# A change to a kernel

A Trainium2 kernel in Tile. Each change is traced through the code before it is run; then its result is given, and at the end why.

## The inputs

From the reference program:

~~~python
D_MODEL = 1024
BATCH = 1
SEQ = 2048
DEPTH = 1
HEAD_DIM = 64
N_HEADS = D_MODEL // HEAD_DIM
N_SB_HEADS = N_HEADS // 2
N_CA_HEADS = N_HEADS - N_SB_HEADS
D_SB = N_SB_HEADS * HEAD_DIM
D_CA = N_CA_HEADS * HEAD_DIM
D_IN = 3 * D_SB + 3 * D_CA
D_FF = 4 * D_MODEL
CHUNK = 64
LEFT_CHUNKS = 8
BAND = (LEFT_CHUNKS + 1) * CHUNK
REL_CLIP = 128
N_REL = 2 * REL_CLIP + 1
Q_BLOCK = 128
EPS = 1e-6
NEG_INF = -1e30
kernel_name = "hybrid_stickbreak_chunkrel_adaln_encoder"
_drawn_inputs = setup_inputs
def setup_inputs(seed: int = 0) -> dict:
    key = jax.random.key(seed)
    ks = jax.random.split(key, 16)
    f32 = jnp.float32
    x = jax.random.normal(ks[0], (BATCH, SEQ, D_MODEL), f32)
    c = jax.random.normal(ks[1], (BATCH, D_MODEL), f32)
    g_norm1 = 1.0 + 0.01 * jax.random.normal(ks[2], (DEPTH, D_MODEL), f32)
    w_in = jax.random.normal(ks[3], (DEPTH, D_MODEL, D_IN), f32) * D_MODEL ** -0.5
    g_q = 1.0 + 0.01 * jax.random.normal(ks[4], (DEPTH, HEAD_DIM), f32)
    g_k = 1.0 + 0.01 * jax.random.normal(ks[5], (DEPTH, HEAD_DIM), f32)
    rel_bias = 0.1 * jax.random.normal(ks[6], (DEPTH, N_CA_HEADS, N_REL), f32)
    w_o = jax.random.normal(ks[7], (DEPTH, D_MODEL, D_MODEL), f32) * D_MODEL ** -0.5
    g_norm2 = 1.0 + 0.01 * jax.random.normal(ks[8], (DEPTH, D_MODEL), f32)
    w1 = jax.random.normal(ks[9], (DEPTH, D_MODEL, D_FF), f32) * D_MODEL ** -0.5
    w2 = jax.random.normal(ks[10], (DEPTH, D_FF, D_MODEL), f32) * D_FF ** -0.5
    w_ada = jax.random.normal(ks[11], (DEPTH, D_MODEL, 6 * D_MODEL), f32) * (0.5 * D_MODEL ** -0.5)
    b_ada = 0.01 * jax.random.normal(ks[12], (DEPTH, 6 * D_MODEL), f32)
    return {"x": x, "c": c, "g_norm1": g_norm1, "w_in": w_in, "g_q": g_q, "g_k": g_k,
            "rel_bias": rel_bias, "w_o": w_o, "g_norm2": g_norm2, "w1": w1, "w2": w2,
            "w_ada": w_ada, "b_ada": b_ada}
def setup_inputs(seed=0):
    import zlib
    import numpy as np
    out = dict(_drawn_inputs(seed))
    spreads = {}
    factors = {'g_norm1': 8.0, 'g_q': 8.0, 'g_k': 8.0, 'rel_bias': 8.0, 'g_norm2': 8.0, 'b_ada': 3.443}
    for name, (base, spread) in spreads.items():
        noise = np.random.default_rng([zlib.crc32(name.encode()), seed]).standard_normal(out[name].shape)
        drawn = base * np.exp(spread * noise) if base else spread * noise
        out[name] = __import__('jax').numpy.asarray(drawn.astype(out[name].dtype))
    for name, factor in factors.items():
        out[name] = (out[name] * factor).astype(out[name].dtype)
    return out
~~~

## The kernel

This version passes the check below. Parts that the changes do not touch are left out, as marked.

~~~python
from contextlib import ExitStack
from itertools import product
import concourse.bass as bass
import concourse.tile as tile
from concourse import mybir
from concourse.masks import make_identity
from concourse._compat import with_exitstack
F32 = mybir.dt.float32
F32R = mybir.dt.float32r
BF16 = mybir.dt.bfloat16
AF = mybir.ActivationFunctionType
ALU = mybir.AluOpType
AX = mybir.AxisListType
PSUM = bass.MemoryType.PSUM
DRAM = bass.MemoryType.DRAM
P = 128
S = 2048
D = 1024
HD = 64
NH = 8
DFF = 4096
KT = D // P
TB = 512
NTB = S // TB
CW = 256
# ... lines 26 to 28 left out
    def __init__(self, tc, eng):
        self.tc, self.eng = tc, eng
# ... lines 31 to 34 left out
    def __init__(self, *homes):
        self.homes = list(homes)
    def tile(self, shape, dtype, tag, name):
        pl, tag, bufs = self.homes.pop(0)
        self.homes.append((pl, tag, bufs))
        return pl.tile(shape, dtype, tag=tag, name=name, bufs=bufs)
class Later:
    def __init__(self):
        self.jobs = []
    def add(self, ticks, job):
        self.jobs.append([ticks, job])
# ... lines 46 to 56 left out
def encoder_kernel(ctx, tc, xT, c, g1, g2, w_in, w_rest, gqk, bias, w_o, w1, w2, w_ada, b_ada, out):
    nc = tc.nc
    act, dve, pool, sp = nc.scalar, nc.vector, nc.gpsimd, nc.sync
# ... lines 60 to 62 left out
    cpool = ctx.enter_context(tc.tile_pool(name="cpool", bufs=1))
    dram = ctx.enter_context(tc.tile_pool(name="dram", bufs=1, space=DRAM))
    rp = ctx.enter_context(tc.tile_pool(name="rp", bufs=2))
    rows = {}
    ring = ctx.enter_context(tc.tile_pool(name="ring", bufs=3))
    padr = ctx.enter_context(tc.tile_pool(name="padr", bufs=1, side="right"))
    padr.tile([P, 56], F32, tag="pad", name="padr")
    pz = ctx.enter_context(tc.tile_pool(name="pz", bufs=4, space=PSUM))
# ... lines 71 to 74 left out
    def scratch(name, shape, *counts):
        return {i: dram.tile(shape, F32, name=name + "_".join(map(str, i))) for i in product(*map(range, counts))}
# ... lines 77 to 80 left out
    scr_x = scratch("scr_x", [P, TB], NTB, KT)
# ... lines 82 to 98 left out
    mod = cpool.tile([P, 6 * KT], F32, name="mod")
# ... lines 100 to 106 left out
    later = Later()
    def split(hi, lo, src, lo_eng=None):
        act.copy(hi, src)
        (lo_eng or dve).tensor_tensor(lo, src, hi.bitcast(F32), op=ALU.subtract)
# ... lines 111 to 117 left out
    def norm_sums(pl, src, tg, eng=None, square=None):
        acc = pl.tile([P, TB], F32, tag="nsa", name=f"nsa{tg}")
# ... lines 120 to 129 left out
        pv = pp.tile([P, TB], F32, tag="ps", name=f"pv{tg}")
# ... lines 131 to 146 left out
    def norm_rstd(pl, pp, acc, tg, meanwhile=None):
# ... lines 148 to 151 left out
    def norm_spread(pp, dg, tg):
        pr = pp.tile([P, TB], F32, tag="ps", name=f"pr{tg}")
# ... lines 154 to 163 left out
    def mm3(ps, st_hi, st_lo, mv_hi, mv_lo, first, last, more=False):
        pe.matmul(ps, st_hi, mv_hi, start=first, stop=False, skip_group_check=more)
        pe.matmul(ps, st_hi, mv_lo, start=False, stop=False, skip_group_check=more)
        pe.matmul(ps, st_lo, mv_hi, start=False, stop=last, skip_group_check=more)
    def store_qk(kind, ca, ps, st, pair, tb, g=None):
# ... lines 169 to 173 left out
        at = (ca, tb, pair)
# ... lines 175 to 179 left out
    def load_residual(g, n, pl):
        xr = temp(f"xr{g}_{n}") if drain else pl.tile([P, TB], F32, tag="xr", name=f"xr{g}_{n}")
# ... lines 182 to 184 left out
    WT = 9
    pa, er = ctx.enter_context(ExitStack()), ctx.enter_context(ExitStack())
    if True:
        xp = er.enter_context(tc.tile_pool(name="xp", bufs=KT + 2, side="right"))
        adaw = er.enter_context(tc.tile_pool(name="adaw", bufs=4, side="right"))
        hp = er.enter_context(tc.tile_pool(name="hp", bufs=1, side="right"))
        np_ = pa.enter_context(tc.tile_pool(name="np_", bufs=2))
# ... lines 192 to 212 left out
        raws, wts, free = {}, {}, [WT]
        def load_raw(key, m, q=None):
            p = key[1]
            if p < 4:
                raws[key, 0] = ring.tile([P, KT, CW], F32, tag="r8", name=f"wr{key[0]}_{p}")
                src = w_in[p]
            else:
                raws[key, m] = ring.tile([P, KT // 2, TB], F32, tag="r8", name=f"wr{key[0]}_{p}_{m}")
                src = w_rest[p // 2 - 2][:, m * KT // 2 : (m + 1) * KT // 2, :]
# ... lines 222 to 227 left out
        def weight_parts(key, m):
# ... lines 229 to 231 left out
            if p < 4:
                src = raws[key, 0][:, 2 * m : 2 * m + 2, :]
                hi, lo = (four(w)[:, :, l, :] for l in range(2))
            else:
                src = raws[key, m // 4][:, m % 4, :]
# ... lines 237 to 258 left out
        def project(key, tb, ht, last):
# ... lines 260 to 264 left out
                    ps = pp.tile([P, TB], F32, tag="ps", name=f"pq{nm}_{n}")
# ... lines 266 to 280 left out
            for tt in range(4):
                ps = pp.tile([P, TB], F32, tag="ps", name=f"pt{nm}_{tt}")
# ... lines 283 to 291 left out
                if kind == 2:
# ... lines 293 to 296 left out
                    for hf, sv in enumerate(svs):
                        half = ps[:, hf * CW : (hf + 1) * CW].rearrange("p (h d) -> p h d", d=HD)
# ... lines 299 to 324 left out
                        pt = pq.tile([P, TB], F32, tag="ps", name=f"px{nm}_{n}")
# ... lines 326 to 353 left out
        loads = [(key, m) for key in keys for m in range(1 if key[1] < 4 else 2)]
# ... lines 355 to 358 left out
        def load_x(tb, q=None):
            xts[tb] = []
            for k in range(KT):
                xt = xp.tile([P, TB], F32, tag="xt", name=f"xt{tb}_{k}")
                (q or sp).dma_start(xt, xT[k * P : (k + 1) * P, tb * TB : (tb + 1) * TB])
                xts[tb].append(xt)
        def start_norm(tb, wait, more):
            tg = f"a{tb}"
            acc = norm_sums(np_, lambda k: xts[tb][k], tg)
            def second():
# ... lines 369 to 374 left out
            norms.add(wait, second)
# ... lines 376 to 383 left out
        whole = {}
        def h_tile(tb):
            if tb % 2:
                return [hxp.tile([P, 2, TB], F32R, tag="hx", name=f"ht{tb}_{k}") for k in range(KT)]
            whole[tb] = hp.tile([P, KT, 2, TB], F32R, tag="hp", name=f"ht{tb}")
# ... lines 389 to 393 left out
        idle = pq.tile([P, TB], F32, tag="ps", name="idle")
# ... lines 395 to 402 left out
        def load_first(k):
            if k % 2 == 0:
                wraw.append(ring.tile([P, 2, 3, CW], F32, tag="r8", name=f"wf{k}"))
# ... lines 406 to 414 left out
        acc = norm_sums(
# ... lines 416 to 443 left out
        pss = [b.tile([P, TB], F32, tag="ps", name=f"pq{p}_3_{n}") for b, (p, n) in zip((pp, pp, pq) * 2, product(first, range(2)))]
# ... lines 445 to 490 left out
        sp = osp
# ... lines 492 to 496 left out
        todo = [(1.5, lambda j=j: ada(j)) for j in range(2 * KT, 6 * KT)]
# ... lines 498 to 529 left out
        def run_job(n):
            nonlocal credit
            key, t = jobs[n][:2], jobs[n][2]
            last = n + 1 == len(jobs) or jobs[n + 1][:2] != key
# ... lines 534 to 537 left out
            bank = project(key, t, hts[t], last)
# ... lines 539 to 554 left out
        for _, job in todo:
# ... lines 556 to 561 left out
    if True:
# ... lines 563 to 565 left out
        ppo = ctx.enter_context(tc.tile_pool(name="ppo", bufs=2, space=PSUM))
        ab = (ppo, "acc", 2)
        ldq = osp
        sp = nc.sync
# ... lines 570 to 593 left out
        def finish(u):
# ... lines 595 to 603 left out
            def add():
                pool.tensor_tensor(o[rows, :], o[rows, :], tmp[rows, :], op=ALU.add)
                if u.h % 2:
                    wait(6 if u.g == 3 else 2, lambda: keep(u, o))
            soon.append(add)
        def wait(steps, job):
            soon.append(job if steps == 1 else lambda: wait(steps - 1, job))
        def keep(u, o):
# ... lines 612 to 618 left out
        class Unit:
            def __init__(self, h, g, first, last):
                self.h, self.g, self.first, self.last = h, g, first, last
                self.nm = f"{self.ca}_{h}_{g}"
                self.ws = []
                self.wt = {}
            def transposes(self, j):
                kb, q0, q1 = self.blocks[j]
                nm = f"{self.nm}_{kb}"
                wt = pz.tile([P, TB], F32, tag="z", name=f"wt{nm}")
# ... lines 629 to 631 left out
            def parts(self, j):
                kb, q0, q1 = self.blocks[j]
                nm = f"{self.nm}_{kb}"
                wt = self.wt[j]
# ... lines 636 to 640 left out
            def values(self, j):
                if j == 0 and self.first:
                    pend["acc"] = ppo.tile([P, TB], F32, tag="acc", name=f"acc{self.nm}")
                self.acc = pend["acc"]
                wh, wl, cols, kb = self.wt.pop(j)
                end = self.last and j == len(self.blocks) - 1
# ... lines 647 to 650 left out
        class SB(Unit):
            ca = 0
            def __init__(self, h, g, c):
                self.c = c
                super().__init__(h, g, c == g, c == NTB - 1)
                self.nm += f"_{c}"
                self.diag = c == g
                self.weight = 0.7 if self.diag else 1.0
                self.blocks = [(kb, 0, kb + 1 if self.diag else 4) for kb in (3, 2, 1, 0)]
            def load(self):
                if self.first:
                    pend["q"] = load_q(0, self.h, self.g)
                    pend["last"] = [None] * 4
                self.q = pend["q"]
                self.carry = pend["last"]
                self.k = self.shared("k", lambda: load_k(0, self.h, self.c, 1, f"{self.g}_{self.c}"))
# ... lines 667 to 680 left out
            def soft1(self, qi):
# ... lines 682 to 690 left out
                op, begin = (ALU.max, masked[:, :n]) if self.diag else (ALU.add, zero.to_broadcast([P, n]))
# ... lines 692 to 702 left out
        class CA(Unit):
            ca = 1
            def __init__(self, h, g):
                super().__init__(h, g, True, True)
                self.weight = 0.9 * (1 if g < NTB - 1 else 0.75)
                self.nk = min(2 * TB, S - g * TB)
                order = [3] + [kb for kb in (4, 2, 1, 0, 5, 6, 7) if kb < self.nk // P]
                self.blocks = [(kb, max(0, kb - 4), min(4, kb + 1)) for kb in order]
            def load(self):
                h, g, nk = self.h, self.g, self.nk
                self.q = load_q(1, h, g)
                if g == 3:
                    k, self.bt = pend["ca"]
                    self.k = k[:, TB:]
                    return
                self.k = load_k(1, h, g, nk // TB, f"{g}")
                self.bt = op.tile([P, WIN], F32, tag="bias", name=f"bias{h}_{g}", bufs=2)
                n = min(WIN, nk)
                sp.dma_start(self.bt[:, :n], scr_b[h,][:, :n])
                pend["ca"] = self.k, self.bt
# ... lines 723 to 785 left out
        class Filler:
            def __init__(self, make, *x):
                self.tiles, self.ws, self.loaders = [], [], []
                self.gen = make(self, *x)
                self.src = next(self.gen)
            def fetch(self, n):
                while len(self.tiles) < n:
                    pl = (hx2, hxp, hxp)[turn[0] % 3]
                    turn[0] += 1
                    for k in range(len(self.tiles), len(self.tiles) + KT // 2):
                        t = pl.tile([P, 2, TB], F32R, tag="hx", name=f"fx{turn[0]}_{k}")
                        sp.dma_start(t.bitcast(F32), self.src(k))
                        self.tiles.append(t)
# ... lines 799 to 802 left out
            def load(self):
                if self.loaders:
                    self.ws.append(self.loaders.pop(0)())
# ... lines 806 to 813 left out
        def fill_qkv(self, tb, ht, pieces):
# ... lines 815 to 828 left out
            def loads(piece):
                if piece not in wide:
                    return [lambda i=i: narrow_load(piece, i) for i in range(2)]
                halves = [(0, 1), (1, 1), (2, 1), (3, 1), (4, 2), (6, 2)]
                if piece != wide[0]:
                    halves = [(0, 2), (2, 1), (3, 1), (4, 1), (5, 1), (6, 2)]
                return [lambda k=k, n=n: wide_load(piece, k, n) for k, n in halves]
            parts = [{} for _ in pieces]
            banks = [(n, j) for n, piece in enumerate(pieces) for j in range(4 if piece in wide else 2)]
            plan = {}
            for n, piece in enumerate(pieces[1:], 1):
                at, old = banks.index((n, 0)) - 1, pieces[n - 1]
# ... lines 841 to 854 left out
            for at, (n, j) in enumerate(banks):
                piece, w = pieces[n], parts[n]
                last = at + 1 == len(banks) or not banks[at + 1][1]
                nm = f"f{tb}_{piece}_{j}"
                ps = dense.tile([P, TB], F32, tag="ps", name=f"p{nm}")
# ... lines 860 to 872 left out
                def keep():
# ... lines 874 to 876 left out
                    else:
# ... lines 878 to 881 left out
                        for hf, sv in enumerate(svs):
                            half = ps[:, hf * CW : (hf + 1) * CW].rearrange("p (h d) -> p h d", d=HD)
# ... lines 884 to 892 left out
        def outproj(self, g):
            def load(n):
                w = ring.tile([P, 2, KT, P], F32R, tag="r8", name=f"ow{g}_{n}")
                sp.dma_start(w.bitcast(F32), scr_wo[n,])
                return w
# ... lines 898 to 914 left out
                ps = dense.tile([P, TB], F32, tag="ps", name=f"po{g}_{n}")
# ... lines 916 to 922 left out
        def finish_row(g, n, ps, xr):
# ... lines 924 to 934 left out
            def add(sq):
                pool.tensor_tensor(rows[g], rows[g], sq, op=ALU.add)
                if n == KT - 1:
                    later.add(3, second)
            def second():
# ... lines 940 to 944 left out
            def spread(y):
                dg = norm_diagonal(op, y, f"m{g}")
                later.add(2, lambda: third(dg))
            def third(dg):
                pr = dense.tile([P, TB], F32, tag="ps", name=f"prm{g}")
# ... lines 950 to 956 left out
        STEPS = 4
# ... lines 958 to 995 left out
        def load(u):
            need = (10,) if u.ca else (2, 3, 0, 1) + ((4,) if u.g == 0 else ())
            if u.g < 2:
                while not all((p, u.g) in have for p in need):
                    for job in soon:
                        job()
                    soon.clear()
                    force(filler[0])
            u.load()
# ... lines 1005 to 1008 left out
        for u in units[:AHEAD]:
            load(u)
        for _ in range(2):
            filler[0].load()
        run_job(len(jobs) - 1)
        units[0].scores(0)
        later.flush()
# ... lines 1016 to 1027 left out
        pool.affine_select(
            out=masked, in_=masked, pattern=[[-1, TB]], base=0, channel_multiplier=1, compare_op=ALU.is_ge, fill=0.0,
        )
        ldq = sp
        steps = [(u, st) for u in units for st in range(STEPS)]
        turns = {STEPS * n: 4 if u.ca else 8 for n, u in enumerate(units) if n and u.ca != units[n - 1].ca}
        for i in range(len(steps) + LAG):
            if i % STEPS == 0:
                if i // STEPS + AHEAD < len(units):
                    load(units[i // STEPS + AHEAD])
# ... lines 1038 to 1040 left out
            front, fs = steps[i] if i < len(steps) else (None, 0)
            back, bs = steps[i - LAG] if i >= LAG else (None, 0)
# ... lines 1043 to 1053 left out
                first.pop(0)()
            for j in js:
                back.parts(j)
                late.append((back, j))
            if front is not None:
                front.soft2(fs)
            for job in done:
                job()
            while len(late) > AVLAG:
                value(*late.pop(0))
            if i + 1 < len(steps):
                u, st = steps[i + 1]
                u.scores(st)
            fill(front.weight if front else 0.6, turns.get(i, 0))
            later.tick()
        for u, j in late:
            value(u, j)
        while soon:
            soon.pop(0)()
        later.flush()
    sp = osp
    drain.append(True)
    ph.close()
# ... lines 1077 to 1082 stand in the diff
    if True:
        opp = pm.enter_context(tc.tile_pool(name="opp", bufs=8, side="right"))
        tp = pm.enter_context(tc.tile_pool(name="tp", bufs=7, side="right"))
        spare = pm.enter_context(tc.tile_pool(name="spare", bufs=1, side="right"))
        accp = pm.enter_context(tc.tile_pool(name="accp", bufs=12, side="right"))
        hop = {k: pm.enter_context(tc.tile_pool(name=f"hop{k}", bufs=1, side="right")) for k in range(2)}
        np2 = pm.enter_context(tc.tile_pool(name="np2", bufs=2, side="right"))
        pp = Banks(zb, zb, ab, db, zb, zb, ab, db)
        def operand(src, nm, eng=None, dst=None):
            o = opp.tile([P, 2, TB], F32R, tag="op", name=f"op{nm}") if dst is None else dst
            split(o[:, 0, :], o[:, 1, :], src, eng)
            return o
        homes = [ring, ring, spare, ring]
        def raw_pair(shape, dtype, name):
            homes.append(homes.pop(0))
            return homes[-1].tile(shape, dtype, tag="r8", name=name)
        def column_sum(eng, out, a, b, op):
            eng.tensor_tensor(out, a, b, op=op)
            return out
        def temp(nm):
            return tp.tile([P, TB], F32, tag="t", name=f"t{nm}")
        def kept(nm):
            return accp.tile([P, TB], F32, tag="c", name=f"c{nm}")
        def bank(nm):
            return pp.tile([P, TB], F32, tag="ps", name=f"ps{nm}")
        steps, jobs = [], {}
        def at(n, job):
            jobs.setdefault(n, []).append(job)
        hops = {}
        def norm2(tb, step):
            acc = rp.tile([P, TB], F32, tag="r", name=f"r{tb}")
            xs = {}
            def load(k):
                xs[k] = temp(f"xn{tb}_{k}")
                sp.dma_start(xs[k], scr_x[tb, k])
            def add(k):
                x = xs.pop(k)
                act.activation(x if k else acc, x, AF.Square)
                if k:
                    dve.tensor_tensor(acc, acc, x, op=ALU.add)
            def second():
                dg = norm_rstd(np2, pp, acc, f"m{tb}")
                def third():
                    pr = bank(f"r{tb}")
                    for i in range(4):
                        pe.matmul(pr[:, i * P : (i + 1) * P], ones, dg[:, i, :], start=True, stop=True)
                    dve.tensor_copy(acc, pr)
                    rows[tb] = acc
                later.add(3, third)
            for k in range(KT):
                at(step + k, lambda k=k: load(k))
                at(step + k + 4, lambda k=k: add(k))
            at(step + KT + 4, lambda: later.add(2, second))
        def right_blocks(mb, k, home):
            y = {}
            tiles = [(nm, 2 * mb + tb, k + HK * kk) for nm, tb, kk in (("11", 1, 0), ("12", 0, 0), ("21", 1, 1), ("22", 0, 1))]
            def load():
                for nm, tb, kk in tiles:
                    y[nm] = home(f"y{mb}_{k}_{nm}")
                    sp.dma_start(y[nm], scr_x[tb, kk])
            def high(i, nm):
                hops[i, k] = hop[k].tile([P, 2, TB], F32R, tag=f"h{i}_{k}", name=f"h{mb}_{i}_{k}")
                act.copy(hops[i, k][:, 0, :], y[nm])
            def low(i, nm):
                dve.tensor_tensor(hops[i, k][:, 1, :], y[nm], hops[i, k][:, 0, :].bitcast(F32), op=ALU.subtract)
            def less(nm, a, b):
                column_sum(dve, y[nm], y[a], y[b], ALU.subtract)
            def scale():
                for nm, tb, kk in tiles:
                    dve.tensor_tensor(y[nm], y[nm], rows[tb], op=ALU.mult)
                    act.activation(
                        y[nm], y[nm], AF.Identity, scale=aff[:, 1, kk : kk + 1], bias=mod[:, 3 * KT + kk : 3 * KT + kk + 1]
                    )
                high(1, "11")
                high(3, "22")
                high(2, "21")
            def mixed():
                low(1, "11")
# ... lines 1161 to 1175 left out
            return load, scale, mixed, rest
        class Step:
            tiles = frees = 1
            def prepare(self):
                pass
            def run(self):
                pass
        class First(Step):
            pair = {}
            def __init__(self, mb, j, i):
                self.mb, self.j, self.i, self.nm = mb, j, i, f"{mb}_{j}_{i}"
                if mb and j == 0 and i in PRODUCTS[:2]:
                    self.tiles = self.frees = 0
            def prepare(self, home=None):
                if (home is None) != (self.tiles > 0):
                    return
                d, j, i = self.fetch(), self.j, self.i
                src = {1: d["11"], 2: d["12"], 4: d["22"]}.get(i)
                self.w = operand(d["S", i] if src is None else src, f"w{self.nm}", dst=home)
            def load(self):
                d, j = First.pair.setdefault((self.mb, self.j), {}), self.j
                if not d:
                    t = raw_pair([P, 2, KT, P], F32, f"w1_{self.mb}_{j}")
                    for s in range(2):
                        d[s] = t[:, s]
                        sp.dma_start(d[s], w1[2 * j + s])
                return d
            def fetch(self):
                d = self.load()
                if "11" not in d:
                    self.sums(d)
                return d
            def sums(self, d):
                for s in range(2):
                    d[f"{s + 1}1"] = d[s][:, 0:HK, :].rearrange("p k f -> p (k f)")
                    d[f"{s + 1}2"] = d[s][:, HK:KT, :].rearrange("p k f -> p (k f)")
                s1, s2, s4 = (temp(f"s{self.nm}_{n}") for n in (0, 1, 3))
                s3 = d["21"]
                column_sum(pool, s1, d["21"], d["22"], ALU.add)
                column_sum(pool, s2, s1, d["11"], ALU.subtract)
                column_sum(pool, s3, d["11"], d["21"], ALU.subtract)
                column_sum(pool, s4, d["12"], s2, ALU.subtract)
                d["S", 5], d["S", 6], d["S", 7], d["S", 3] = s1, s2, s3, s4
            def run(self):
                d, i, nm = First.pair[self.mb, self.j], self.i, self.nm
                home = {2: 1, 4: 7}.get(i, i)
# ... lines 1222 to 1224 left out
                for k in range(HK):
                    ks = slice(k * P, (k + 1) * P)
                    h = hops[i, k]
                    first, last = home == i and k == 0, k == HK - 1
# ... lines 1229 to 1232 left out
                if i == 6:
                    column_sum(dve, d["u"], ps, d["u"], ALU.add)
                if i == 5:
                    d["v"] = column_sum(dve, kept(f"v{nm}"), ps, d["u"], ALU.add)
                if i == 7:
                    d["c22"] = self.hidden(column_sum(dve, kept(f"x{nm}"), ps, d["v"], ALU.add), 3)
                if i == 2:
                    d["c11"] = kept(f"y{nm}")
# ... lines 1241 to 1243 left out
                    later.add(2, lambda: self.keep(1, c11))
                if i == 3:
                    c12 = self.hidden(column_sum(dve, d["v"], ps, d["v"], ALU.add))
                    def rest():
                        t1 = column_sum(dve, kept(f"a{nm}"), c12, d["c11"], ALU.subtract)
                        self.keep(5, t1)
                        d["t2"] = column_sum(dve, kept(f"b{nm}"), d["c22"], t1, ALU.subtract)
                        self.keep(6, d["t2"])
                        self.keep(7, column_sum(dve, c12, d["c22"], c12, ALU.subtract))
                    later.add(2, rest)
                if i == 4:
                    c21 = self.hidden(column_sum(dve, d["u"], ps, d["u"], ALU.add), 2)
                    def end():
                        self.keep(4, column_sum(dve, kept(f"e{nm}"), c21, d["t2"], ALU.subtract))
                        del First.pair[self.mb, self.j]
                    later.add(2, end)
            def hidden(self, c, i=None):
                act.activation(c, c, AF.Relu)
                act.activation(c, c, AF.Square)
                if i:
                    later.add(2, lambda: self.keep(i, c))
                return c
            def keep(self, i, src):
                sp.dma_start(scr_hid[self.mb, i, self.j // 2][:, self.j % 2, :], src)
        def second_sums(j, step):
            t = []
            def load():
                t.append(raw_pair([P, 2, 2, TB], F32, f"w2s_{j}"))
                for s in range(2):
                    sp.dma_start(t[0][:, s].rearrange("p r n -> p (r n)"), w2[2 * j + s])
            def out(i, dst, a, b, op):
                tile = {nm: t[0][:, s, r, :] for nm, s, r in (("11", 0, 0), ("21", 0, 1), ("12", 1, 0), ("22", 1, 1))}
                column_sum(dve, tile[dst], tile[a], tile[b], op)
                sp.dma_start(scr_s[i - 1 if i < 7 else 0, j // 2][:, j % 2, :], tile[dst])
            at(step - (6 if j else 0), load)
            sums = ((5, "22", "21", "22", ALU.add), (7, "21", "11", "21", ALU.subtract))
            sums += ((6, "11", "22", "11", ALU.subtract), (3, "12", "12", "11", ALU.subtract))
            for n, x in enumerate(sums):
                at(step + n + (0 if j else 4), lambda x=x: out(*x))
        class Second(Step):
            tiles = frees = 2
            banks, raws, whole = {}, {}, {}
            def __init__(self, mb, i, j):
                self.mb, self.i, self.j, self.nm = mb, i, j, f"{mb}_{i}_{j}"
            def load(self):
                mb, i, j = self.mb, self.i, self.j
                t = raw_pair([P, 2, 2, TB], F32, f"hw{self.nm}")
                h, w = t[:, 0], t[:, 1]
                sp.dma_start(h, scr_hid[mb, i, j // 2])
                if i in (1, 2, 4):
                    r, s = {1: (0, 0), 2: (0, 1), 4: (1, 1)}[i]
                    for q in range(2):
                        sp.dma_start(w[:, q, :], w2[2 * (j + q) + s][:, r * TB : (r + 1) * TB])
                else:
                    sp.dma_start(w, scr_s[i - 1 if i < 7 else 0, j // 2])
                Second.raws[mb, i, j // 2] = h, w
            def prepare(self):
                mb, i, j = self.mb, self.i, self.j
                h, w = Second.raws[mb, i, j // 2]
                self.h = operand(h[:, j % 2, :], f"h{self.nm}")
                self.w = operand(w[:, j % 2, :], f"v{self.nm}")
            def run(self):
# ... lines 1306 to 1316 stand in the diff
                        Second.banks[i][n], self.w[:, 0, ns], self.w[:, 1, ns], self.h[:, 0, :], self.h[:, 1, :],
                        j == 0, j == NP - 1,
                    )
# ... lines 1320 to 1354 stand in the diff
                self.g, self.n = g, n
                self.tiles = 0 if at else KT
                self.frees = KT if at == KT - 1 else 0
            def fetch(self, *ks):
                for k in range(*ks):
                    m = Mixed.parts[k] = opp.tile([P, 2, TB], F32R, tag="op", name=f"opm{self.g}_{k}")
                    sp.dma_start(m.bitcast(F32), scr_m[self.g, k])
            def load(self):
                g, n = self.g, self.n
                self.w = resident.pop(n, None)
                if self.w is None:
                    self.w = ring.tile([P, 2, KT, P], F32R, tag="r8", name=f"wo{g}_{n}")
                    sp.dma_start(self.w.bitcast(F32), scr_wo[n,])
            def load_row(self):
                g, n = self.g, self.n
                self.xr = kept(f"xr{g}_{n}")
                sp.dma_start(self.xr, xT[n * P : (n + 1) * P, g * TB : (g + 1) * TB])
            def run(self):
                g, n = self.g, self.n
                w = self.w
                ps = bank(f"o{g}_{n}")
                for k in range(KT):
                    m = Mixed.parts[k]
                    mm3(ps, w[:, 0, k, :], w[:, 1, k, :], m[:, 0, :], m[:, 1, :], k == 0, k == KT - 1)
                self.then()
                residual(g, n, ps, self.xr)
                later.add(2, stores.pop())
        LEFT = 3
        steps += [Mixed(0, (KT - LEFT + n) % KT, n) for n in range(KT)]
        for n in range(KT):
            steps[n].then = lambda n=n: (
                steps[n + LEFT].load() if n + LEFT < KT else steps[KT].fetch() if n + LEFT == KT else None
            )
# ... lines 1388 to 1413 stand in the diff
                blocks[k][n]()
        left = filler.pop(0)
        def row():
            while force(left) is False:
                pass
            while len(stores) > 2:
                stores.pop(0)()
            return force(left)
        steps[0].fetch(0, KT // 2)
        row()
        row()
        some(0, 0)
        steps[0].fetch(KT // 2, KT - 2)
        row()
        some(0, 1)
        steps[0].fetch(KT - 2, KT)
        row()
        some(0, 2)
        some(1, 0)
        while row() is not None:
            pass
        while stores:
            stores.pop(0)()
        hx.close()
        hop.update({k: pm.enter_context(tc.tile_pool(name=f"hop{k}", bufs=1)) for k in (2, 3)})
        for n in set(resident) - set(range(KT - LEFT, KT)):
            del resident[n]
        for m in range(LEFT):
            steps[m].load()
        pieces = ((0, 3), (1, 1)), ((1, 2), (2, 0)), ((1, 3), (2, 1)), ((2, 2), (3, 0)), ((2, 3), (3, 1)), ((3, 2),), ((3, 3),)
        for n, now in enumerate(pieces):
            for k, m in now:
                at(n, lambda k=k, m=m: some(k, m))
        ready, used = KT, 0
        ahead = iter(steps[1:])
        nxt = next(ahead)
        for n, s in enumerate(steps):
            while nxt is not None and ready - used + nxt.tiles <= 8:
                nxt.prepare()
                ready += nxt.tiles
                nxt = next(ahead, None)
            for m in (0, 1) if n == 0 else (n + 1,):
                if m < KT:
                    steps[m].load_row()
            if n == KT - 1:
                firsts = spare.tile([P, 2, 2, TB], F32R, tag="r8", name="opr")
                for m in range(2):
                    steps[KT + m].prepare(firsts[:, m])
            for job in jobs.get(n, ()):
                job()
            s.run()
            used += s.frees
            later.tick()
def _lay_out(i):
# ... lines 1468 to 1470 left out
    return {
# ... lines 1472 to 1481 left out
        "w2": i["w2"][0].reshape(DFF // P, P, D),
# ... lines 1483 to 1501 left out
~~~

## The check

Each version is built for the chip and then run in the instruction-level simulator with its race detector on. The run must end, and the outputs must be finite and agree with the reference within bounds. A version can fail by a data race, a semaphore race, a deadlock, NaN or inf, wrong values, a read of memory that it has not written, or a refusal by the build. The simulator fills memory that was never written with NaN and refuses most reads of bytes that still belong to an earlier tile. Tile gives a tile its slot at its first write; tiles of one tag take their slots in the order in which the code first writes them, while other ready work may be reordered; a deadlock over slots is found when the kernel is built.

## Change 1, to the kernel above

~~~diff
--- before.py
+++ after.py
@@ -1077,6 +1077,12 @@
     NP = DFF // P // 2
     HK = KT // 2
     PRODUCTS = (1, 6, 5, 7, 2, 3, 4)
+    PLAIN = (1, 6, 5, 7)
+    OUTER = (1, 5, 6, 3, 7, 2, 4)
+    HOME = {1: 1, 2: 1, 5: 5, 3: 5, 6: 6, 7: 6, 4: 6}
+    HP = NP // 2
+    CN = TB // 2
+    scr_t = {(i, pr): dram.tile([P, HP, CN], F32, name=f"scr_t{i}_{pr}") for i in (2, 3, 4) for pr in (3, 5, 6, 7)}
     scr_hid = scratch("scr_hid", [P, 2, TB], 2, 8, NP // 2)
     scr_s = scratch("scr_s", [P, 2, TB], 7, NP // 2)
     pm = ctx.enter_context(ExitStack())
@@ -1306,11 +1312,6 @@
                 mb, i, j = self.mb, self.i, self.j
                 if j == 0:
                     Second.banks[i] = [bank(f"{self.nm}_{n}") for n in range(HK)]
-                if i not in (1, 6, 5):
-                    if j == NP // 2 - 1:
-                        self.load_base()
-                    if NP // 2 + 2 < j <= NP // 2 + 2 + HK:
-                        self.base(j - NP // 2 - 3)
                 for n in range(HK):
                     ns = slice(n * P, (n + 1) * P)
                     mm3(
@@ -1320,35 +1321,157 @@
                 if j == NP - 1:
                     for n in range(HK):
                         self.out(n, Second.banks[i][n])
-            def load_base(self):
-                i, d = self.i, Second.whole
-                for n in range(HK):
-                    d["x", n] = temp(f"x{self.nm}_{n}")
-                    sp.dma_start(d["x", n], scr_x[2 * self.mb + (i in (2, 4)), n + HK * (i in (7, 4))])
-            def base(self, n):
-                i, d = self.i, Second.whole
-                nn = n + HK * (i in (7, 4))
-                x, u = d["x", n], d[{7: "v", 2: "s", 3: "v", 4: "u"}[i], n]
-                dve.scalar_tensor_tensor(x, u, mod[:, 5 * KT + nn : 5 * KT + nn + 1], x, op0=ALU.mult, op1=ALU.add)
             def out(self, n, ps):
-                i, d = self.i, Second.whole
-                tb = 2 * self.mb + (i in (2, 4))
+                mb, i, d = self.mb, self.i, Second.whole
                 if i == 1:
                     d["s", n] = kept(f"s{self.nm}_{n}")
                     act.copy(d["s", n], ps)
+                if i == 6:
+                    column_sum(dve, d["s", n], ps, d["s", n], ALU.add)
+                if i == 5:
+                    d["v", n] = column_sum(dve, kept(f"v{self.nm}_{n}"), ps, d["s", n], ALU.add)
+                if i == 7:
+                    column_sum(dve, d["s", n], ps, d["s", n], ALU.add)
+                    x = d["x", 1, 1, n]
+                    weigh(x, ps, HK + n)
+                    sp.dma_start(rows_of(out, mb, HK + n, 0), x)
+        def weigh(x, a, n):
+            dve.scalar_tensor_tensor(x, a, mod[:, 5 * KT + n : 5 * KT + n + 1], x, op0=ALU.mult, op1=ALU.add)
+        def rows_of(t, mb, n, odd):
+            tb = 2 * mb + odd
+            return t[n * P : (n + 1) * P, tb * TB : (tb + 1) * TB]
+        def update(mb, r, odd, acc, load, begin, keep=True):
+            d = Second.whole
+            def fetch(n):
+                d["x", r, 1 - odd, n] = x = temp(f"xu{mb}_{r}{odd}_{n}")
+                sp.dma_start(x, scr_x[2 * mb + odd, HK * r + n])
+            def add(n):
+                x = d["x", r, 1 - odd, n]
+                weigh(x, d[acc, n], HK * r + n)
+                if keep:
+                    later.add(1, lambda: sp.dma_start(scr_x[2 * mb + odd, HK * r + n], x))
+            for n in range(HK):
+                at(load + n // 2, lambda n=n: fetch(n))
+                at(begin + n, lambda n=n: add(n))
+        def plain(mb, i):
+            f = len(steps)
+            steps.extend(Second(mb, i, j) for j in range(NP))
+            if i == 6:
+                update(mb, 0, 1, "s", f + 4, f + 8)
+            if i == 5:
+                update(mb, 0, 0, "v", f + NP - 6, f + NP)
+            if i == 7:
+                update(mb, 1, 0, "v", f + 3, f + 8, False)
+                update(mb, 1, 1, "s", f + NP - 5, f + NP)
+            return f
+        def outer_sums(i, m, step):
+            t = []
+            def load():
+                t.append(raw_pair([P, 2, 2, TB], F32, f"wt{i}_{m}"))
+                for a in range(2):
+                    if i == 3:
+                        sp.dma_start(t[0][:, a], scr_s[2, HP // 2 * a + m])
+                        continue
+                    r, s = {2: (0, 1), 4: (1, 1)}[i]
+                    j = HP * a + 2 * m
+                    for q in range(2):
+                        sp.dma_start(t[0][:, a, q, :], w2[2 * (j + q) + s][:, r * TB : (r + 1) * TB])
+            def sums(pr, dst, a, b, op):
+                v = {nm: t[0][:, h, :, c * CN : (c + 1) * CN] for nm, h, c in (("11", 0, 0), ("12", 1, 0), ("21", 0, 1), ("22", 1, 1))}
+                column_sum(dve, v[dst], v[a], v[b], op)
+                sp.dma_start(scr_t[i, pr][:, 2 * m : 2 * m + 2, :], v[dst])
+            at(step - 6, load)
+            todo = ((5, "22", "21", "22", ALU.add), (7, "21", "11", "21", ALU.subtract))
+            todo += ((6, "11", "22", "11", ALU.subtract), (3, "12", "12", "11", ALU.subtract))
+            for n, x in enumerate(todo):
+                at(step + n, lambda x=x: sums(*x))
+        class Outer(Step):
+            raws, banks, outs = {}, {}, {}
+            def __init__(self, i, q, k):
+                self.i, self.q, self.pr, self.k = i, q, OUTER[q], k
+                self.nm = f"{i}_{self.pr}_{k}"
+                self.tiles, self.frees = 2 - k % 2, 1 + k % 2
+            def load(self):
+                i, pr = self.i, self.pr
+                t = Outer.raws[i, pr] = raw_pair([P, HP, CN], F32, f"l{self.nm}")
+                if (i, pr) in scr_t:
+                    sp.dma_start(t, scr_t[i, pr])
                     return
-                if i == 6:
-                    d["u", n] = column_sum(dve, kept(f"u{self.nm}_{n}"), ps, d["s", n], ALU.add)
+                a, h = {1: (0, 0), 2: (1, 0), 4: (1, 1)}[pr]
+                if i == 3:
+                    for m in range(HP // 2):
+                        src = scr_s[2, HP // 2 * a + m]
+                        sp.dma_start(t[:, 2 * m : 2 * m + 2], src[:, :, h * CN : (h + 1) * CN])
                     return
-                if i == 5:
-                    d["v", n] = column_sum(dve, kept(f"v{self.nm}_{n}"), ps, d["u", n], ALU.add)
-                    return
-                if i == 7:
-                    column_sum(dve, d["u", n], ps, d["u", n], ALU.add)
-                nn = n + HK * (i in (7, 4))
-                x = d["x", n]
-                dve.scalar_tensor_tensor(x, ps, mod[:, 5 * KT + nn : 5 * KT + nn + 1], x, op0=ALU.mult, op1=ALU.add)
-                sp.dma_start(out[nn * P : (nn + 1) * P, tb * TB : (tb + 1) * TB], x)
+                r, s = {2: (0, 1), 4: (1, 1)}[i]
+                src = w2.rearrange("(j s) p d -> s p j d", s=2)[s]
+                sp.dma_start(t, src[:, HP * a : HP * (a + 1), r * TB + h * CN : r * TB + (h + 1) * CN])
+            def prepare(self):
+                i, k = self.i, self.k
+                self.r = operand(halves[self.pr, k // 2][:, k % 2, :], f"r{self.nm}")
+                if k % 2 == 0:
+                    o = Outer.l = opp.tile([P, 2, 2, CN], F32R, tag="op", name=f"ol{self.nm}")
+                    split(o[:, 0], o[:, 1], Outer.raws[i, self.pr][:, k : k + 2, :])
+                self.l = Outer.l
+            def run(self):
+                pr, k = self.pr, self.k
+                home = HOME[pr]
+                for n in range(2):
+                    if k == 0 and pr in (1, 5):
+                        Outer.banks[pr, n] = bank(f"{self.nm}_{n}")
+                    ps = Outer.banks[home, n]
+                    ns = slice(n * P, (n + 1) * P)
+                    begun = pr not in (1, 5)
+                    mm3(
+                        ps, self.l[:, 0, k % 2, ns], self.l[:, 1, k % 2, ns], self.r[:, 0, :], self.r[:, 1, :],
+                        k == 0 and not begun, k == HP - 1, begun,
+                    )
+                if k == HP - 1:
+                    for n in range(2):
+                        self.end(n)
+            def end(self, n):
+                pr, ps = self.pr, Outer.banks[HOME[self.pr], n]
+                if pr == 1:
+                    Outer.banks[6, n] = bank(f"{self.nm}_s{n}")
+                    act.copy(Outer.banks[6, n], ps)
+                for b, last in {5: (("22", 0),), 6: (("12", 0),), 3: (("12", 1),), 7: (("22", 1),), 2: (("11", 1),), 4: (("21", 1),)}.get(pr, ()):
+                    x = Outer.outs[b, n]
+                    mb, row, odd = self.place(b, n)
+                    weigh(x, ps, row)
+                    if last:
+                        sp.dma_start(rows_of(out, mb, row, odd), x)
+            def place(self, b, n):
+                r, odd = {2: (0, 1), 3: (0, 0), 4: (1, 1)}[self.i]
+                return 2 - int(b[1]), HK * r + 2 * (int(b[0]) - 1) + n, odd
+            def load_x(self, b):
+                for n in range(2):
+                    mb, row, odd = self.place(b, n)
+                    Outer.outs[b, n] = x = temp(f"xo{self.i}_{b}_{n}")
+                    sp.dma_start(x, scr_x[2 * mb + odd, row])
+        halves = {}
+        def half(i, pr, g):
+            mb, a = {1: (1, 0), 5: (0, 0), 3: (0, 1), 2: (1, 1)}[pr]
+            t = halves[pr, g] = hop[g].tile([P, 2, TB], F32, tag=f"h{pr}_{g}", name=f"r{i}_{pr}_{g}")
+            sp.dma_start(t, scr_hid[mb, i, HP // 2 * a + g])
+        def half_sum(i, pr, g):
+            x, y = {5: (5, 1), 6: (3, 5), 7: (6, 1), 4: (2, 6)}[pr]
+            t = hop[g].tile([P, 2, TB], F32, tag=f"h{pr}_{g}", name=f"r{i}_{pr}_{g}") if pr != 5 else halves[5, g]
+            column_sum(dve, t, halves[x, g], halves[y, g], ALU.subtract)
+            halves[pr, g] = t
+        def outer(i, plan):
+            f = len(steps)
+            steps.extend(Outer(i, q, k) for q in range(7) for k in range(HP))
+            for g in range(HP // 2):
+                for pr, (begin, gap) in plan["load"].items():
+                    at(begin + gap * g, lambda pr=pr, g=g: half(i, pr, g))
+                for pr, (begin, gap) in plan["sum"].items():
+                    at(begin + gap * g, lambda pr=pr, g=g: half_sum(i, pr, g))
+            for q in range(7):
+                at(f + HP * q - 12, steps[f + HP * q].load)
+            for pr, b in ((5, "22"), (6, "12"), (2, "11"), (4, "21")):
+                s = steps[f + HP * OUTER.index(pr)]
+                at(f + HP * OUTER.index(pr) + 1, lambda s=s, b=b: s.load_x(b))
+            return f
         class Mixed(Step):
             parts = {}
             def __init__(self, g, n, at):
@@ -1388,26 +1511,44 @@
         for mb in (1, 0):
             begin = len(steps)
             steps += [First(mb, j, i) for j in range(NP) for i in PRODUCTS]
+            end = len(steps)
             for j in range(NP):
                 f = steps[begin + 7 * j]
                 if mb:
                     second_sums(j, begin + 7 * j + 2)
+                elif j < 12:
+                    outer_sums((2, 3, 4)[j // 4], j % 4, begin + 7 * j + 9)
                 if j > mb:
                     at(begin + max(7 * j - 13, 2 if mb else -6), f.load)
                     at(begin + 7 * j - 9, f.fetch)
-            if not mb:
-                at(begin - 8, steps[begin].load)
             if mb:
-                end = len(steps)
                 norm2(1, end - 8)
                 norm2(0, end)
                 for k in range(HK):
-                    begins = end + 16 + 10 * k
+                    begins = end + 16 + 11 * k
                     for n, job in zip((0, 5, 7, 9), right_blocks(0, k, temp)):
                         at(begins + n, job)
-            steps += [Second(mb, i, j) for i in PRODUCTS for j in range(NP)]
-            for n in range(begin + 7 * NP, len(steps), 2):
-                at(n - 7 - max(0, begin + 7 * NP + 4 - n) // 2 * mb, steps[n].load)
+                for i in PLAIN:
+                    plain(1, i)
+                for n in range(end, len(steps), 2):
+                    at(n - 7 - max(0, end + 4 - n) // 2, steps[n].load)
+            else:
+                at(begin - 8, steps[begin].load)
+        def plain_loads(f, lead):
+            for m in range(0, NP, 2):
+                at(f + m - max(7, lead - m), steps[f + m].load)
+        f = plain(0, 1)
+        plain_loads(f, 7)
+        plain_loads(plain(0, 6), 7)
+        plan = {"load": {1: (f + 1, 3), 5: (f + 2, 3), 3: (f + 13, 2), 2: (f + 21, 2)}}
+        plan["sum"] = {5: (f + 6, 3), 6: (f + 17, 2), 7: (f + 20, 2), 4: (f + 25, 2)}
+        for i, p in ((2, 5), (3, 7), (4, None)):
+            f = outer(i, plan)
+            if p:
+                plain_loads(plain(0, p), 12)
+            e = f + 7 * HP
+            plan = {"load": {1: (f + 6, 2), 5: (f + 17, 2), 3: (f + 30, 2), 2: (f + 46, 2)}}
+            plan["sum"] = {5: (f + 23, 2), 6: (f + 36, 2), 7: (e + 2, 2), 4: (e + 5, 2)}
         blocks = [right_blocks(1, k, kept if k else temp) for k in range(HK)]
         def some(k, *ns):
             for n in ns:
~~~

### Trace

1. Hunks in order.
   - Constants, plus twelve DRAM tiles `scr_t{i}_{pr}` of shape [128, 8, 256] (`NP`=16, `HP`=8, `CN`=256).
   - `Second.run` loses `load_base` and `base`.
   - `Second.out` now keeps only `s` and `v`. `update` adds bases into `scr_x`.
   - New: `outer_sums` (`raw_pair` slots), `Outer` (`opp`, six banks), `half` and `half_sum` (`hop[g]` tags `h{pr}_{g}`), `outer`.
   - The step list becomes plain 1, 6, 5, 7 for mb 1. For mb 0 it becomes plain 1, 6, outer 2, plain 5, outer 3, plain 7, outer 4. The right-block spacing goes from 10 to 11.

2. Does the outer level of the product survive? The removed code built i=2 on P1, i=3 on v=P1+P6+P5, i=7 on P7+v and i=4 on P1+P6+P7. Now `update(mb, 0, 1, "s", f + 4, f + 8)` runs in plain 6, whose `out` changes `s` only at f+15, so it adds P1. Plain 5 makes v, and its adds begin at f+16. Plain 7 adds v at f+8..f+11 and P7 at f+15; then `s`, now P1+P6+P7, is added from f+16. All four sums match.

3. Is the inner algebra right? `outer_sums` gives 22←A21+A22 (S1), 21←A11−A21 (S3), 11←S1−A11 (S2), 12←A12−S2 (S4). Each destination is overwritten only after its old value was last needed. `half_sum` gives T1=B12−B11, then T2=B22−T1, then T2−B11=B22−B12, then B21−T2. The last is the negative of the usual term, and bank 6 adds it, which is the required sign. Results: "22" gets P5 and then P1+P6+P7. "12" gets P1+P6 and then P5+P3. "11" gets P1+P2. "21" gets P1+P6+P7+P4. All are correct.

4. Indices. `place` gives mb 1 for column 1 and mb 0 for column 2. `half` puts (mb1,a0) in B11, (mb0,a0) in B12, (mb0,a1) in B22 and (mb1,a1) in B21. A12 is `(1, 0)`: contraction half 1, output half 0, which agrees with "12" in `outer_sums`. Rows are `HK * r + 2 * (int(b[0]) - 1) + n`, so 256 outputs form two row blocks. The w2 view `"(j s) p d -> s p j d"` picks 2j+s, as the load in `Second` does. `scr_t` is filled by m=0..3 in slices 2m:2m+2, all eight entries, during the mb 0 First steps j=1..12. For i=3 the source `scr_s[2, ...]` was written in the mb 1 First steps.

5. Is every half in place before `prepare` reads the dictionary? For outer 2, starting at f+32, the last loads are f+27 and the last sum is f+31 (pr 4). Pr 4 runs at f+80. Reloads for outer 3, with f now outer 2's start: h1_g at f+6+2g, while Outer k=2g+1 runs at f+2g+1 and was prepared before that. h5 reloads at f+17 (pr 5 ends at f+15). h3_g reloads at f+30+2g; its second reader runs at f+25+2g. New T2 comes at f+36 (pr 6 ended at f+23). h2_g reloads at f+46+2g, with its reader at f+41+2g. T3 and T4 come after e=f+56. No name is replaced early.

6. Raw slots: four, in rotation. Outer loads fall at f−12, f−4, f+4. The load at f+4 takes the slot of the one at f−12, whose last reader, k=6, is prepared near f+2. Around the entry the order is m10, L0, m12, m14, L1. L1 at f−4 takes m10's slot, prepared by f−8. On return to plain, loads fall at F−12, F−8, F−4, F−1. The last outer tile, loaded at F−20, is finished by about F−6. In the First steps, w1 and `outer_sums` tiles alternate, so reuse comes 14 steps later against lives of at most 12. This closes.

7. Operand slots. Even k takes r and l (2) and frees 1; odd k takes 1 and frees 2, since `l` serves both. The sum balances at 3 per pair within 8. [P,2,2,256] has the bytes of [P,2,512]. The l operand `[:, 0, k % 2, ns]` is [128,128] and r is [128,512].

8. Temps: seven slots. In plain 7 for mb 1, four x tiles live to `out` at f+15, and four more are fetched at f+11 and f+12: eight. The eighth waits for an x whose last access is its DMA to `out`, also on `sp`. Does this cycle? The matmuls up to f+15 need loads issued by about f+8, and the freeing DMA does not depend on the eighth tile. Later temps (`s1`, `s2`, `s4` of First j=0) stand behind it in the tag, but the matmuls that free x do not use them. Ready work of other tiles may pass the blocked first write, so there is no dependency cycle. With right blocks (four y plus four x at f+4), y is freed by compute that needs no later temp; for k=3, `rest` at end+58 precedes `add(3)` at end+59.

9. Kept tiles: the `u` set is gone, so `s` and `v` hold 8 of 12 before First uses them. The adds that free `s` start at the fourth-to-last needed point, f+16..f+19, and depend on no new kept tile.

10. PSUM seeding. `act.copy(Outer.banks[6, n], ps)` writes a non-zero seed, and pr 6 then runs with start false. The Trainium skill on PSUM says ScalarE writes leave the bits alone, and a matmul without `first_mm` adds only where the bit is set. Are they set? Earlier tenants of all eight banks in this stretch are First, Second or Outer groups writing 128 partitions × 512 columns, which set every bit. The exceptions, `norm2`'s groups of four `start=True` slices, leave only the bits of each group's last slice set. They happen in the mb 1 part; 112 First steps and two plain groups follow, four banks each, covering the rotation. The seed is added to.

11. Bank counts: plain 6 takes four, then outer 2 takes 2 (home 1), 2 (home 6) and 2 (home 5). The next plain's four banks follow the end of pr 4. Home 1 stays live to pr 2, with six held of eight. Bank 5 is read by `weigh` and then accumulated by pr 3; these touch one tile, so Tile orders them. A start on one bank does not clear another's bits.

12. Legality: `weigh` takes one PSUM input and SBUF others; all operands start at partition 0. DMA touches only SBUF and DRAM. `load_x` at F+9 comes after the `scr_x` stores of `update`, last near F+20 only for rows that were issued at F+16−16..F+19−16. Correction: plain's f+16 is F, so the stores are issued by about F+4, before F+9.

13. Forecast: no fault found. The riskiest accesses are the non-zero seed in bank 6, closed by full-width earlier groups, and the eighth temp of step 8, closed by the absence of a dependency cycle. A pass is expected, with some doubt about slot scheduling.

Verdict before the run: it passes the check (chance of passing: 77 in 100).

### Result

The version deadlocked.

~~~text
DeadlockException: Deadlock detected!
Tile txu1_01_3_20727 (needed by I-20728, InstDMACopy from kernel.py::33) is waiting for a slot of tag 't' of pool 'tp' (bufs=7); all of that tag's slots are held by txu1_01_0_20689, txu1_01_1_20691, txu1_01_2_20725, ty0_0_11_20593, ty0_0_12_20595, ty0_0_21_20597, ty0_0_22_20599.
If the tiles on a line above must be live at the same time, raise bufs= for their tag or give some of them another tag.
  line 1638, in kernel: with tile.TileContext(nc) as tc:
~~~

## Trying a fix

The message names `txu1_01_3`, an `update` tile for mb 1, waiting on the seven `tp` slots: `txu1_01_0` to `txu1_01_2` and four `ty0_0_*`. With E=`end`, block 0 loads y at E+16 and last uses it in `rest` at E+25; plain 6 fetches x at E+20 and E+21: eight tiles. x is freed only by stores after E+24, on `sp` behind the waiting load. `rest` likely sits behind operands of E+28, whose raw load at E+21 also follows it. The line `d["x", r, 1 - odd, n] = x = temp(...)` set this off; step 8 wrongly passed it. Plain 5 (E+43) and plain 7 (E+52, E+60) repeat it. A repair needs slots outside `tp`: `accp` has 12, `s` and `v` hold eight. Plain 7's first fetch must also follow plain 5's stores.

~~~diff
--- before.py
+++ after.py
@@ -1344,5 +1344,5 @@
             d = Second.whole
             def fetch(n):
-                d["x", r, 1 - odd, n] = x = temp(f"xu{mb}_{r}{odd}_{n}")
+                d["x", r, 1 - odd, n] = x = kept(f"xu{mb}_{r}{odd}_{n}")
                 sp.dma_start(x, scr_x[2 * mb + odd, HK * r + n])
             def add(n):
@@ -1362,5 +1362,5 @@
                 update(mb, 0, 0, "v", f + NP - 6, f + NP)
             if i == 7:
-                update(mb, 1, 0, "v", f + 3, f + 8, False)
+                update(mb, 1, 0, "v", f + 5, f + 8, False)
                 update(mb, 1, 1, "s", f + NP - 5, f + NP)
             return f
~~~

Right blocks keep `tp` with four tiles at a time. In `accp`, plain 5 peaks at s, x and v: twelve. Plain 7 fetches at E+53 and E+54, after plain 5's last add at E+51, again twelve; its second set at E+59 and E+60 replaces v, last read at E+59. First tiles follow once these drain. The peaks leave no spare slot, and left-out lines or later outer steps may hide a second fault; a pass is more likely than not. Chance of passing: 70 in 100.

The patched version passed the check.

The pass shows that the two changed lines together cure the deadlock. The refused tile is fetched in plain 6, before the fetches that the second line delays, so its cure is the move to `accp`. The pass does not confirm the guessed `sp` chain, and the body of `rest` is left out, so the last use of y there is inferred. The patched version was not run on a chip. "Plain 7's first fetch must also follow plain 5's stores" is unproven: under one reading of the left-out `tick`, `f + 3` also fits twelve slots. No run tested the move without that delay; the delay gives up two steps of lead for those fetches. "A repair needs slots outside `tp`" is too strong: the message also offers a larger `bufs` for the tag, and that was not tried.

## Why change 1 failed

The rule is a count: `tp` was opened with `bufs=7`, and a wait for an eighth slot is harmless only if the work that frees a slot does not itself stand behind that wait. The count comes from the code, and the refusal from the build's message. The order behind `sp` is the likely reason why nothing could free a slot.

Before the change no plain product of this stretch fetched x beside a right block. `load_base` took its four tiles at j = 7 for i = 7, 2, 3 and 4. With spacing 10 the last right block ended at end+55, the step at which plain 7 took them.

On a chip. The build stops while the instructions are being ordered, so no program exists and nothing reaches a chip.

The trace in hindsight. Step 8 went wrong. It counted "four y plus four x at f+4", over the seven slots, and closed it with "y is freed by compute that needs no later temp". That checked only temps. It assumed that work behind the blocked DMA could always pass it, and for the right blocks it did not list the x stores and raw loads on `sp`. It then gave the k=3 timing instead of k=0, the block beside which plain 6 fetches x. Step 13 repeats the error: it finds no fault and takes the eighth temp as closed by the absence of a cycle.

Step 9 already held the way out: `s` and `v` hold 8 of 12 in `accp`, which leaves four slots for one set of x tiles. The patched version uses them, and v's four slots once v has been read, and so also clears the later crowding in plain 5 and plain 7, including the pair of x sets that step 8 had counted as eight.

To carry over. When a change adds tiles to a shared tag, count live tiles per step against `bufs` for every overlapping job. If the count exceeds it, list everything queued behind the blocked first write, including the stores and loads on which the holders' release rests, before calling the wait harmless.
